# A change to a kernel

A Trainium2 kernel in Tile for eight cores. Each change is traced through the code before it is run; then its result is given, and at the end why.

## The inputs

From the reference program:

~~~python
D_MODEL = 1024
BATCH = 1
SEQ = 2048
DEPTH = 1
HEAD_DIM = 64
ATTN_WIDTH = D_MODEL // 2
CONV_WIDTH = D_MODEL // 4
POOL_WIDTH = D_MODEL // 4
MIX_WIDTH = ATTN_WIDTH + CONV_WIDTH + POOL_WIDTH
N_Q_HEADS = ATTN_WIDTH // HEAD_DIM
N_KV_HEADS = 2
KV_WIDTH = N_KV_HEADS * HEAD_DIM
CONV_K = 3
POOL_WINDOWS = (2, 4, 8, 16)
POOL_GROUP = POOL_WIDTH // len(POOL_WINDOWS)
IN_WIDTH = ATTN_WIDTH + 2 * KV_WIDTH + 3 * CONV_WIDTH + POOL_WIDTH
D_FF = 4 * D_MODEL
WINDOW = 128
BLOCK = 128
N_BUCKETS = 32
MAX_DISTANCE = 128
EPS = 1e-6
NEG = -1e30
kernel_name = "hymba_style_conv_swa_pool_hybrid"
_drawn_inputs = setup_float32
def setup_float32(seed: int = 0) -> dict:
    key = jax.random.key(0)
    ks = jax.random.split(key, 14)
    f32 = jnp.float32
    nrm = lambda k, shape, s: jax.random.normal(k, shape, f32) * s
    return {
        "x": nrm(ks[0], (BATCH, SEQ, D_MODEL), 1.0),
        "norm1": 1.0 + nrm(ks[1], (DEPTH, D_MODEL), 0.02),
        "w_in": nrm(ks[2], (DEPTH, D_MODEL, IN_WIDTH), D_MODEL ** -0.5),
        "conv_w": nrm(ks[3], (DEPTH, CONV_K, CONV_WIDTH), CONV_K ** -0.5),
        "sinks": nrm(ks[4], (DEPTH, N_Q_HEADS), 0.5),
        "pool_w": nrm(ks[5], (DEPTH, len(POOL_WINDOWS), POOL_GROUP, POOL_GROUP), POOL_GROUP ** -0.5),
        "pool_scale": 1.0 + nrm(ks[6], (DEPTH, POOL_WIDTH), 0.02),
        "w_out": nrm(ks[7], (DEPTH, MIX_WIDTH, D_MODEL), MIX_WIDTH ** -0.5),
        "norm2": 1.0 + nrm(ks[8], (DEPTH, D_MODEL), 0.02),
        "w1": nrm(ks[9], (DEPTH, D_MODEL, D_FF), D_MODEL ** -0.5),
        "w2": nrm(ks[10], (DEPTH, D_FF, D_MODEL), D_FF ** -0.5),
        "rel_bias": nrm(ks[11], (N_BUCKETS, N_Q_HEADS), 0.2),
        "final_norm": 1.0 + nrm(ks[12], (D_MODEL,), 0.02),
    }
def setup_float32(seed=0):
    import zlib
    import numpy as np
    out = dict(_drawn_inputs(seed))
    spreads = {}
    factors = {'norm1': 3.039,
     'sinks': 64.0,
     'pool_scale': 30.387,
     'norm2': 13.27,
     'rel_bias': 3.468,
     'final_norm': 8.313}
    for name, (base, spread) in spreads.items():
        noise = np.random.default_rng([zlib.crc32(name.encode()), seed]).standard_normal(out[name].shape)
        drawn = base * np.exp(spread * noise) if base else spread * noise
        out[name] = __import__('jax').numpy.asarray(drawn.astype(out[name].dtype))
    for name, factor in factors.items():
        out[name] = (out[name] * factor).astype(out[name].dtype)
    return out
def setup_inputs():
    return {k: jnp.asarray(v).astype(jnp.bfloat16) for k, v in setup_float32(0).items()}
~~~

## The kernel

This version passes the check below. Lines that stand in the diff are not repeated here, as marked.

~~~python
from contextlib import ExitStack
import ml_dtypes
import numpy as np
import concourse.bass as bass
import concourse.tile as tile
from concourse import mybir
BF = mybir.dt.bfloat16
F32 = mybir.dt.float32
ALU = mybir.AluOpType
ACT = mybir.ActivationFunctionType
AX = mybir.AxisListType
D = 1024
KT = 8
W_IN = 1792
DFF = 4096
FT = 32
EPS = 1e-6
NEG = -1e30
WINS = (2, 4, 8, 16)
def input_shard_spec():
    return {}
def _bucket(dist):
    n = np.maximum(dist, 0)
    nf = np.maximum(n, 1).astype(np.float32)
    large = 16 + (np.log(nf / np.float32(16)) / np.float32(np.log(8.0)) * np.float32(16)).astype(np.int32)
    large = np.minimum(large, 31)
    return np.where(n < 16, n, large)
def _consts():
    bf = ml_dtypes.bfloat16
    ident = np.eye(128, dtype=np.float32)
    flip = ident[::-1]
    pair = np.concatenate([np.concatenate([np.eye(64), np.eye(64)], 1)] * 2, 0).astype(np.float32)
    idj = np.concatenate([ident, flip], axis=1).astype(bf)
    i = np.arange(384)
    dist = 255 - i
    ok = (dist >= 0) & (dist < 128)
    onehot = np.zeros((33, 384), np.float32)
    b = _bucket(np.clip(dist, 0, 127))
    for c in range(384):
        if ok[c]:
            onehot[b[c], c] = 1.0
        else:
            onehot[32, c] = 1.0
    percore = np.zeros((8, 128, 40), np.float32)
    percore[1:, :, 0] = 1.0
    percore[0, :, 1] = NEG
    for blk in range(2):
        for half in range(2):
            w = WINS[blk * 2 + half]
            ps = slice(half * 64, half * 64 + 64)
            percore[:, ps, 2 + blk] = 1.0 / w
            for t in range(16):
                percore[:, ps, 4 + blk * 16 + t] = 1.0 / w
                percore[0, ps, 4 + blk * 16 + t] = 1.0 / min(t + 1, w)
    return idj, onehot.astype(bf), percore, pair
def kernel(tc: tile.TileContext, ins: dict, outs: list) -> None:
    nc = tc.nc
    idj_np, onehot_np, percore_np, pair_np = _consts()
    idj_d = nc.inline_tensor(idj_np, name="c_idj")
    oneh_d = nc.inline_tensor(onehot_np, name="c_onehot")
    pc_d = nc.inline_tensor(percore_np, name="c_percore")
    pair_d = nc.inline_tensor(pair_np, name="c_pair")
    x_d, out_d = ins["x"][0], outs[0][0]
    w_in = ins["w_in"][0]
    w_out = ins["w_out"][0]
    w1 = ins["w1"][0]
    w2 = ins["w2"][0]
    st = ExitStack()
    with st:
        wp = st.enter_context(tc.tile_pool(name="wst", bufs=9))
        pm = st.enter_context(tc.psum_pool(name="pmm", bufs=6))
        ptp = st.enter_context(tc.psum_pool(name="ptp", bufs=2))
        cpp = st.enter_context(tc.tile_pool(name="persist", bufs=1))
        est = ExitStack()
        cp = est.enter_context(tc.tile_pool(name="early", bufs=1))
        sp = est.enter_context(tc.tile_pool(name="work", bufs=2))
        dp = st.enter_context(tc.tile_pool(name="dscr", bufs=1, space=bass.MemoryType.DRAM))
        win = cp.tile([128, KT, W_IN], BF, name="win")
        w_in_r = w_in.rearrange("(k p) n -> p k n", p=128)
        def load_win(lo, hi):
            nc.sync.dma_start(out=win[:, :, lo:hi], in_=w_in_r[:, :, lo:hi])
        rb = cp.tile([33, 8], BF, name="rb")
        nc.vector.memset(rb[:], NEG)
        warm = cp.tile([128, 512], BF, name="warm")
        nc.vector.memset(warm[:], 0.0)
        epsc = cpp.tile([128, 1], F32, name="epsc")
        nc.vector.memset(epsc[:], EPS)
        ones32 = cp.tile([128, 128], F32, name="ones32")
# ... lines 89 to 104 stand in the diff
        flip = idj[:, 128:256]
        g1 = cp.tile([128, KT], BF, name="g1")
        nc.scalar.dma_start(out=g1[:], in_=ins["norm1"][0].rearrange("(k p) -> p k", p=128))
# ... lines 108 to 116 stand in the diff
        cw = cp.tile([128, 2, 3], BF, name="cw")
        for b in range(2):
            nc.sync.dma_start(
                out=cw[:, b, :], in_=ins["conv_w"][0].rearrange("k (b p) -> b p k", b=2)[b]
            )
        load_win(1024, 1280)
        load_win(1280, 1536)
        psl = cp.tile([128, 2], BF, name="psl")
        nc.sync.dma_start(out=psl[:], in_=ins["pool_scale"][0].rearrange("(b p) -> p b", b=2))
        for h in range(2):
            nc.sync.dma_start(
                out=pw[h * 64:h * 64 + 64, :, h * 64:h * 64 + 64],
# ... lines 129 to 159 stand in the diff
        for c in range(8):
# ... lines 161 to 202 stand in the diff
        nc.vector.tensor_tensor(out=rs3[:, 0:1], in0=rs3[:, 0:1], in1=pc[:, 0:1], op=ALU.mult)
        dex = cp.tile([128, 1], F32, name="dex")
        nc.scalar.activation(dex[:], epsc[:], ACT.Exp)
        dg = cp.tile([128, 3, 128], F32, name="dg")
        for b in range(3):
            nc.vector.tensor_scalar(out=dg[:, b, :], in0=ident, scalar1=rs3[:, b:b + 1], scalar2=None, op0=ALU.mult)
        def proj(cols, t0, t1):
            ps = pm.tile([128, t1 - t0], F32, name="mm")
            for k in range(KT):
                nc.tensor.matmul(ps[:], lhsT=win[:, k, cols], rhs=hT[:, k, t0:t1], start=k == 0, stop=k == KT - 1)
            return ps
        psk = proj(slice(512, 640), 0, 384)
        psv = pm.tile([128, 3, 128], F32, name="mm")
        for b in range(3):
            for k in range(KT):
                nc.tensor.matmul(psv[:, b, :], lhsT=hT[:, k, b * 128:b * 128 + 128], rhs=win[:, k, 640:768],
# ... lines 219 to 228 stand in the diff
        nc.vector.tensor_tensor(out=kTn[:], in0=psk[:], in1=rrow[:], op=ALU.mult)
        kTs = cp.tile([128, 384], BF, name="kTs")
        nc.scalar.activation(kTs[64:128, :], kTn[0:64, :], ACT.Copy)
        nc.vector.tensor_copy(out=kTs[0:64, :], in_=kTn[64:128, :])
        kTt = ((kTn, kTs), (kTs, kTn))
        v = cp.tile([128, 3, 128], BF, name="v")
        for b in range(3):
            nc.scalar.activation(v[:, b, :], psv[:, b, :], ACT.Copy, scale=rs3[:, b:b + 1])
        qT = cp.tile([128, 4, 256], BF, name="qT")
        for g2_ in range(2):
            psq = pm.tile([128, 2, 256], F32, name="mm")
            for gi in range(2):
                g = g2_ * 2 + gi
                for k in range(KT):
                    nc.tensor.matmul(psq[:, gi, :], lhsT=win[:, k, g * 128:g * 128 + 128], rhs=hT[:, k, 128:384],
                                     start=k == 0, stop=k == KT - 1)
            nc.vector.tensor_tensor(out=qT[:, g2_ * 2:g2_ * 2 + 2, :], in0=psq[:],
                                    in1=rrow8[:].unsqueeze(1).to_broadcast([128, 2, 256]), op=ALU.mult)
        mixT = cp.tile([128, KT, 256], BF, name="mixT")
        mx = [cp.tile([128, 8], F32, name=f"mx{b}") for b in range(2)]
        sm = [cp.tile([128, 8], F32, name=f"sm{b}") for b in range(2)]
        P = [cp.tile([128, 8, 256], BF, name=f"P{b}") for b in range(2)]
        tb0 = cp.tile([128, 8, 128], BF, name="tb0")
        nsink = cp.tile([128, 8], F32, name="nsink")
        sink32 = cp.tile([128, 8], F32, name="sink32")
        cw32 = cp.tile([128, 2, 3], F32, name="cw32")
        psl32 = cp.tile([128, 2], F32, name="psl32")
        banks, dgs, pTs, po = {}, {}, {}, {}
        def s_pe(b, kv):
            tv = tb[:].rearrange("p (k i r) j -> p k r i j", k=2, i=2)
            t0v = tb0[:].rearrange("p (k i r) j -> p k r i j", k=2, i=2)
            bk = [pm.tile([128, 2, 256], F32, name="mm") for _ in range(2)]
            for r in range(2):
                if b == 0:
                    nc.tensor.matmul(bk[r][:, :, 0:128], lhsT=flip, rhs=t0v[:, kv, r], start=True, stop=False,
                                     skip_group_check=True)
                    nc.tensor.matmul(bk[r][:, :, 128:256], lhsT=flip, rhs=tv[:, kv, r, :, 128:256], start=False,
                                     stop=False, skip_group_check=True)
                else:
                    nc.tensor.matmul(bk[r][:], lhsT=flip, rhs=tv[:, kv, r], start=True, stop=False,
                                     skip_group_check=True)
            for i in range(2):
                for r in range(2):
                    pr = slice(r * 64, r * 64 + 64)
                    nc.tensor.matmul(
                        bk[r][:, i, :], lhsT=qT[pr, kv * 2 + i, b * 128:b * 128 + 128],
                        rhs=kTt[kv][r][pr, b * 128:b * 128 + 256], start=False, stop=i == 1, skip_group_check=True,
                    )
            banks[b, kv] = bk
        def s_max(b, kv):
            hs = slice(kv * 4, kv * 4 + 4)
            for r in range(2):
                h0 = kv * 4 + r * 2
                nc.vector.tensor_reduce(out=mx[b][:, h0:h0 + 2], in_=banks[b, kv][r][:], axis=AX.X, op=ALU.max,
                                        negate=True)
                nc.vector.tensor_tensor(out=mx[b][:, h0:h0 + 2], in0=mx[b][:, h0:h0 + 2], in1=nsink[:, h0:h0 + 2],
                                        op=ALU.min)
        def s_exp(b, kv):
            for h in range(kv * 4, kv * 4 + 4):
                nc.scalar.activation(P[b][:, h, :], banks[b, kv][(h // 2) % 2][:, h % 2, :], ACT.Exp,
                                     bias=mx[b][:, h:h + 1], accum_out=sm[b][:, h:h + 1])
        es_t = {}
        def s_es(b, kv):
# ... lines 292 to 299 stand in the diff
            nc.vector.tensor_tensor(out=smv, in0=smv, in1=es_t[b, kv][:], op=ALU.add)
# ... lines 301 to 309 stand in the diff
            for j in range(2):
                pt = ptp.tile([128, 4, 128], F32, name="pt")
                for g in range(4):
                    nc.tensor.matmul(pt[:, g, :], lhsT=P[b][:, kv * 4 + g, j * 128:j * 128 + 128],
                                     rhs=dgs[b, kv][:, g], start=True, stop=True)
                if j == 0:
                    nc.vector.tensor_copy(out=pT[:, j], in_=pt[:])
# ... lines 317 to 338 stand in the diff
            ut[b] = u
        def conv_fir(b):
            u = ut[b]
            y = sp.tile([128, 256], F32, name="y")
            nc.vector.tensor_scalar(out=y[:], in0=u[:, 0:256], scalar1=cw32[:, b, 0:1], scalar2=None, op0=ALU.mult)
            for i in (1, 2):
                nc.vector.scalar_tensor_tensor(out=y[:], in0=u[:, i:i + 256], scalar=cw32[:, b, i:i + 1], in1=y[:],
                                               op0=ALU.mult, op1=ALU.add)
            nc.gpsimd.tensor_tensor(out=y[:], in0=y[:], in1=rrow[:, 128:384], op=ALU.mult)
            yt[b] = y
        def conv_b(b):
            psb = proj(slice(768 + b * 128, 896 + b * 128), 128, 384)
            nc.vector.tensor_tensor(out=mixT[:, 4 + b, :], in0=psb[:], in1=yt[b][:], op=ALU.mult)
        pt32, pwin, plt = {}, {}, {}
        def pool_p(b):
            c0 = b * 128
            pp = proj(slice(1536 + c0, 1664 + c0), 112, 384)
            p = sp.tile([128, 272], F32, name="p")
            nc.vector.tensor_tensor(out=p[:], in0=pp[:], in1=rrow[:, 112:384], op=ALU.mult)
            pt32[b] = p
        def pool_w(b):
# ... lines 360 to 419 stand in the diff
            for k in ks:
                for n in range(2):
# ... lines 422 to 593 stand in the diff
~~~

## The check

Each version is built for the chip and then run in the instruction-level simulator with its race detector on. The run must end, and the outputs must be finite and agree with the reference within bounds. A version can fail by a data race, a semaphore race, a deadlock, NaN or inf, wrong values, a read of memory that it has not written, or a refusal by the build. The simulator fills memory that was never written with NaN and refuses most reads of bytes that still belong to an earlier tile. Tile gives a tile its slot at its first write; tiles of one tag take their slots in the order in which the code first writes them, while other ready work may be reordered; a deadlock over slots is found when the kernel is built.

## Change 1, to the kernel above

~~~diff
--- before.py
+++ after.py
@@ -89,16 +89,15 @@
         nc.vector.memset(ones32[:], 1.0)
         pw = cp.tile([128, 2, 128], BF, name="pw")
         nc.vector.memset(pw[:], 0.0)
-        load_win(512, 768)
         pid = nc.sync.partition_id()
         xt = cp.tile([128, 3, D], BF, name="xt")
         for b in (1, 2):
             nc.sync.dma_start(out=xt[:, b, :], in_=x_d[bass.ds(pid * 256 + (b - 1) * 128, 128), :])
         nc.sync.dma_start(out=xt[:, 0, :], in_=x_d[bass.ds(((pid + 7) % 8) * 256 + 128, 128), :])
+        load_win(512, 768)
         pc = cp.tile([128, 40], F32, name="pc")
         nc.sync.dma_start(out=pc[:], in_=pc_d[bass.ds(pid, 1), :, :].rearrange("o p c -> (o p) c"))
         load_win(0, 256)
-        load_win(256, 512)
         idj = cp.tile([128, 256], BF, name="idj")
         nc.scalar.dma_start(out=idj[:], in_=idj_d[:, :])
         ident = idj[:, 0:128]
@@ -108,9 +107,24 @@
         nc.gpsimd.dma_start(out=rb[0:32, :], in_=ins["rel_bias"][:, :])
         oneh = cp.tile([33, 384], BF, name="oneh")
         nc.gpsimd.dma_start(out=oneh[:], in_=oneh_d[:, :])
+        mst = ExitStack()
+        ET = mybir.EngineType
+        mst.enter_context(tc.manual_schedule(engines={ET.PE, ET.Activation, ET.DVE, ET.Pool}))
         scr = dp.tile([8, 384], BF, name="scr")
         rsb = cp.tile([8, 384], BF, name="rsb")
         tb = cp.tile([128, 8, 256], BF, name="tb")
+        dsq = cpp.tile([128, 1], F32, name="dsq")
+        nc.scalar.activation(dsq[:], epsc[:], ACT.Sqrt)
+        wps = pm.tile([128, 512], F32, name="mm")
+        for i in range(8):
+            nc.tensor.matmul(wps[:], lhsT=warm[:, 0:128], rhs=warm[:], start=True, stop=True)
+        pb = pm.tile([8, 384], F32, name="mm")
+        nc.tensor.matmul(pb[:], lhsT=rb[:], rhs=oneh[:], start=True, stop=True)
+        nc.vector.tensor_copy(out=rsb[:], in_=pb[:])
+        nc.sync.dma_start(out=scr[:], in_=rsb[:])
+        load_win(256, 512)
+        s = scr[:]
+        nc.sync.dma_start(out=tb[:], in_=bass.AP(s.tensor, s.offset, [[1, 128], [384, 8], [1, 256]]))
         load_win(1536, 1792)
         sinks = cp.tile([128, 8], BF, name="sinks")
         nc.sync.dma_start(out=sinks[:], in_=ins["sinks"][0].partition_broadcast(128))
@@ -129,31 +143,29 @@
                 in_=ins["pool_w"][0].rearrange("(b h) c d -> h c b d", h=2)[h],
             )
         load_win(768, 1024)
-        g2 = cpp.tile([128, KT], BF, name="g2")
-        nc.sync.dma_start(out=g2[:], in_=ins["norm2"][0].rearrange("(k p) -> p k", p=128))
-        xr = cp.tile([128, 2, 512], BF, name="xr")
+        xr = cp.tile([128, 4, 512], BF, name="xr")
         for n in range(2):
             nc.sync.dma_start(
                 out=xr[n * 64:n * 64 + 64, :, :],
-                in_=x_d[bass.ds(pid * 256 + 128, 128), n * 512:n * 512 + 512].rearrange("(s t) c -> t s c", s=2),
+                in_=x_d[bass.ds(pid * 256, 256), n * 512:n * 512 + 512].rearrange("(s t) c -> t s c", s=4),
             )
         wo = cp.tile([128, KT, D], BF, name="wo")
         wo_r = w_out.rearrange("(g p) n -> p g n", p=128)
         for k in (4, 6, 0, 2):
             nc.sync.dma_start(out=wo[:, k:k + 2, :], in_=wo_r[:, k:k + 2, :])
+        g2 = cpp.tile([128, KT], BF, name="g2")
+        nc.sync.dma_start(out=g2[:], in_=ins["norm2"][0].rearrange("(k p) -> p k", p=128))
         pair = cpp.tile([128, 128], F32, name="pair")
         nc.sync.dma_start(out=pair[:], in_=pair_d[:, :])
         w1_r = w1.rearrange("(k p) n -> p k n", p=128)
         w2_r = w2.rearrange("(f p) n -> p f n", p=128)
         w1c, w2c = [], []
-        gfa = cpp.tile([128, D], BF, name="gfa")
         gfb = cpp.tile([128, 512], BF, name="gfb")
         for c in range(8):
             t = wp.tile([128, KT, 512], BF, name=f"w1c{c}", tag="w")
             nc.sync.dma_start(out=t[:], in_=w1_r[:, :, c * 512:(c + 1) * 512])
             w1c.append(t)
             if c == 1:
-                nc.sync.dma_start(out=gfa[:], in_=ins["final_norm"][:].partition_broadcast(128))
                 for n in range(2):
                     nc.sync.dma_start(out=gfb[n * 64:n * 64 + 64, :],
                                       in_=ins["final_norm"][n * 512:n * 512 + 512].partition_broadcast(64))
@@ -161,42 +173,30 @@
             t = wp.tile([128, 4, D], BF, name=f"w2c{c}", tag="w")
             nc.sync.dma_start(out=t[:], in_=w2_r[:, c * 4:(c + 1) * 4, :])
             w2c.append(t)
-        mst = ExitStack()
-        ET = mybir.EngineType
-        mst.enter_context(tc.manual_schedule(engines={ET.PE, ET.Activation, ET.DVE, ET.Pool}))
-        dsq = cpp.tile([128, 1], F32, name="dsq")
-        nc.scalar.activation(dsq[:], epsc[:], ACT.Sqrt)
-        wps = pm.tile([128, 512], F32, name="mm")
-        for i in range(8):
-            nc.tensor.matmul(wps[:], lhsT=warm[:, 0:128], rhs=warm[:], start=True, stop=True)
-        pb = pm.tile([8, 384], F32, name="mm")
-        nc.tensor.matmul(pb[:], lhsT=rb[:], rhs=oneh[:], start=True, stop=True)
-        nc.vector.tensor_copy(out=rsb[:], in_=pb[:])
-        nc.gpsimd.dma_start(out=scr[:], in_=rsb[:])
-        s = scr[:]
-        nc.gpsimd.dma_start(out=tb[:], in_=bass.AP(s.tensor, s.offset, [[1, 128], [384, 8], [1, 256]]))
         hT = cp.tile([128, KT, 384], BF, name="hT")
         def bcast_k(g, k0, kn, n):
             return g[:, k0:k0 + kn].unsqueeze(2).to_broadcast([128, kn, n])
         g1f = cp.tile([128, KT], F32, name="g1f")
         nc.vector.tensor_copy(out=g1f[:], in_=g1[:])
+        ms3 = cp.tile([128, 3], F32, name="ms3")
+        def sq_act(b):
+            junk = sp.tile([128, D], BF, name="junk", bufs=1)
+            nc.scalar.activation(junk[:], xt[:, b, :], ACT.Square, scale=1.0 / 32.0, accum_out=ms3[:, b:b + 1])
+        sq_act(1)
+        KD = 5
         for b in (1, 2, 0):
-            KD = 5 if b == 0 else 6
-            pt = ptp.tile([128, KT, 128], BF, name="pt")
+            ptd = ptp.tile([128, KD, 128], BF, name="pt")
+            pta = pm.tile([128, KT - KD, 128], BF, name="mm")
             for k in range(KT):
-                nc.tensor.transpose(pt[:, k, :], xt[:, b, k * 128:k * 128 + 128], ident)
+                nc.tensor.transpose(ptd[:, k, :] if k < KD else pta[:, k - KD, :], xt[:, b, k * 128:k * 128 + 128], ident)
             ts = slice(b * 128, b * 128 + 128)
-            nc.vector.tensor_tensor(out=hT[:, 0:KD, ts], in0=pt[:, 0:KD], in1=bcast_k(g1, 0, KD, 128), op=ALU.mult)
+            nc.vector.tensor_tensor(out=hT[:, 0:KD, ts], in0=ptd[:], in1=bcast_k(g1, 0, KD, 128), op=ALU.mult)
             for k in range(KD, KT):
-                nc.scalar.activation(hT[:, k, ts], pt[:, k, :], ACT.Copy, scale=g1f[:, k:k + 1])
-        ms3 = cp.tile([128, 3], F32, name="ms3")
-        for b in (1, 2, 0):
-            junk = sp.tile([128, D], BF, name="xb" if b == 0 else "junk", bufs=1)
-            if b == 0:
-                nc.vector.scalar_tensor_tensor(out=junk[:], in0=xt[:, b, :], scalar=1.0 / D, in1=xt[:, b, :],
-                                               op0=ALU.mult, op1=ALU.mult, accum_out=ms3[:, b:b + 1])
-            else:
-                nc.scalar.activation(junk[:], xt[:, b, :], ACT.Square, scale=1.0 / 32.0, accum_out=ms3[:, b:b + 1])
+                nc.scalar.activation(hT[:, k, ts], pta[:, k - KD, :], ACT.Copy, scale=g1f[:, k:k + 1])
+        sq_act(2)
+        xb = sp.tile([128, D], BF, name="xb", bufs=1)
+        nc.vector.scalar_tensor_tensor(out=xb[:], in0=xt[:, 0, :], scalar=1.0 / D, in1=xt[:, 0, :],
+                                       op0=ALU.mult, op1=ALU.mult, accum_out=ms3[:, 0:1])
         rs3 = cp.tile([128, 3], F32, name="rs3")
         nc.scalar.activation(rs3[:], ms3[:], ACT.Sqrt, bias=epsc[:])
         nc.vector.reciprocal(out=rs3[:], in_=rs3[:])
@@ -219,10 +219,10 @@
                                  start=k == 0, stop=k == KT - 1)
         prr = ptp.tile([128, 384], F32, name="pt")
         nc.tensor.matmul(prr[:], lhsT=ones32[:], rhs=dg[:].rearrange("p b t -> p (b t)"), start=True, stop=True)
-        rrow8 = cp.tile([128, 256], F32, name="rrow8")
-        nc.scalar.activation(rrow8[:], prr[:, 128:384], ACT.Copy, scale=0.125)
         rrow = cp.tile([128, 384], F32, name="rrow")
         nc.vector.tensor_copy(out=rrow[:], in_=prr[:])
+        rrow8 = cp.tile([128, 256], F32, name="rrow8")
+        nc.scalar.activation(rrow8[:], rrow[:, 128:384], ACT.Copy, scale=0.125)
         rrow2 = cp.tile([128, 258], F32, name="rrow2")
         nc.gpsimd.tensor_tensor(out=rrow2[:], in0=rrow[:, 126:384], in1=rrow[:, 126:384], op=ALU.mult)
         kTn = cp.tile([128, 384], BF, name="kTn")
@@ -292,8 +292,9 @@
             hs = slice(kv * 4, kv * 4 + 4)
             es = sp.tile([128, 4], F32, name="es")
             nc.vector.tensor_tensor(out=es[:], in0=sink32[:, hs], in1=mx[b][:, hs], op=ALU.add)
-            nc.scalar.activation(es[:], es[:], ACT.Exp)
             es_t[b, kv] = es
+        def s_es_exp(b, kv):
+            nc.scalar.activation(es_t[b, kv][:], es_t[b, kv][:], ACT.Exp)
         def s_norm(b, kv):
             hs = slice(kv * 4, kv * 4 + 4)
             smv = sm[b][:, hs]
@@ -301,9 +302,13 @@
             nc.vector.reciprocal(out=smv, in_=smv)
             d = sp.tile([128, 4, 128], BF, name="dgs")
             dgs[b, kv] = d
-            for g in range(4):
-                nc.vector.tensor_scalar(out=d[:, g], in0=ident, scalar1=sm[b][:, kv * 4 + g:kv * 4 + g + 1],
-                                        scalar2=None, op0=ALU.mult)
+            if b == 0:
+                nc.gpsimd.tensor_tensor(out=d[:], in0=ident.unsqueeze(1).to_broadcast([128, 4, 128]),
+                                        in1=smv.unsqueeze(2).to_broadcast([128, 4, 128]), op=ALU.mult)
+            else:
+                for g in range(4):
+                    nc.vector.tensor_scalar(out=d[:, g], in0=ident, scalar1=sm[b][:, kv * 4 + g:kv * 4 + g + 1],
+                                            scalar2=None, op0=ALU.mult)
         def pt_(b, kv):
             pT = sp.tile([128, 2, 4, 128], BF, name="pT", bufs=4)
             pTs[b, kv] = pT
@@ -317,22 +322,25 @@
                 else:
                     nc.scalar.activation(pT[:, j], pt[:], ACT.Copy)
         def pv(b):
-            po_ = pm.tile([128, 4, 128], F32, name="mm")
-            po[b] = po_
             for kv in range(2):
+                po_ = pm.tile([128, 2, 128], F32, name="mm")
                 for j in range(2):
                     for r in range(2):
-                        nc.tensor.matmul(po_[r * 64:r * 64 + 64, kv * 2:kv * 2 + 2],
+                        nc.tensor.matmul(po_[r * 64:r * 64 + 64, :],
                                          lhsT=v[:, b + j, kv * 64:kv * 64 + 64], rhs=pTs[b, kv][:, j, r * 2:r * 2 + 2],
                                          start=j == 0, stop=j == 1, skip_group_check=True)
-            nc.vector.tensor_copy(out=mixT[:, 0:2, b * 128:b * 128 + 128], in_=po_[:, 0:2])
-            nc.scalar.activation(mixT[:, 2:4, b * 128:b * 128 + 128], po_[:, 2:4], ACT.Copy)
+                dst = mixT[:, kv * 2:kv * 2 + 2, b * 128:b * 128 + 128]
+                if kv == 0:
+                    nc.vector.tensor_copy(out=dst, in_=po_[:])
+                else:
+                    nc.scalar.activation(dst, po_[:], ACT.Copy)
         ut, yt = {}, {}
         def conv_u(b):
             c0 = b * 128
             psc_ = proj(slice(1024 + c0, 1152 + c0), 126, 384)
             cs = sp.tile([128, 258], F32, name="cs", bufs=1)
-            nc.vector.tensor_tensor(out=cs[:], in0=psc_[:], in1=rrow2[:], op=ALU.mult)
+            nc.scalar.activation(cs[:], psc_[:], ACT.Copy)
+            nc.gpsimd.tensor_tensor(out=cs[:], in0=cs[:], in1=rrow2[:], op=ALU.mult)
             psh = proj(slice(1280 + c0, 1408 + c0), 126, 384)
             u = sp.tile([128, 258], F32, name="u", bufs=1)
             nc.vector.tensor_tensor(out=u[:], in0=psh[:], in1=cs[:], op=ALU.mult)
@@ -360,60 +368,29 @@
             cur, w = pt32[b], 1
             top = 4 if b == 0 else 16
             while w < top:
-                nxt = sp.tile([128, 272], F32, name=f"win{w}", bufs=2 if w < 4 else 1)
+                nxt = sp.tile([128, 272], F32, name=f"win{w}", bufs=1)
                 lo = slice(64, 128) if w * 2 == top else slice(0, 128)
+                if w * 2 == top:
+                    nc.scalar.activation(nxt[0:64, 16:272], cur[0:64, 16:272], ACT.Copy)
                 nc.gpsimd.tensor_tensor(out=nxt[lo, w * 2 - 1:272], in0=cur[lo, w * 2 - 1:272],
                                         in1=cur[lo, w - 1:272 - w], op=ALU.add)
-                if w * 2 == top:
-                    pwin[b] = (cur, nxt)
                 cur, w = nxt, w * 2
             p = pt32[b]
             pl = sp.tile([128, 256], BF, name="pl")
             plt[b] = pl
-            t16 = sp.tile([128, 16], F32, name="t16")
-            for h in range(2):
-                hs = slice(h * 64, h * 64 + 64)
-                nc.gpsimd.tensor_tensor(out=t16[hs, :], in0=pwin[b][h][hs, 16:32], in1=pc[hs, 4 + 16 * b:20 + 16 * b],
-                                        op=ALU.mult)
-            nc.gpsimd.tensor_tensor(out=pl[:, 0:16], in0=t16[:], in1=p[:, 16:32], op=ALU.subtract)
-        def pool_f(b):
-            for h in range(2):
-                hs = slice(h * 64, h * 64 + 64)
-                nc.vector.scalar_tensor_tensor(out=plt[b][hs, 16:], in0=pwin[b][h][hs, 32:272],
-                                               scalar=pc[hs, 2 + b:3 + b], in1=pt32[b][hs, 32:272],
-                                               op0=ALU.mult, op1=ALU.subtract)
+            nc.gpsimd.tensor_tensor(out=cur[:, 16:32], in0=cur[:, 16:32], in1=pc[:, 4 + 16 * b:20 + 16 * b], op=ALU.mult)
+            nc.gpsimd.tensor_tensor(out=cur[:, 32:272], in0=cur[:, 32:272],
+                                    in1=pc[:, 2 + b:3 + b].to_broadcast([128, 240]), op=ALU.mult)
+            nc.gpsimd.tensor_tensor(out=pl[:], in0=cur[:, 16:272], in1=p[:, 16:272], op=ALU.subtract)
         def pool_mix(b):
             pq = pm.tile([128, 256], F32, name="mm")
             nc.tensor.matmul(pq[:], lhsT=pw[:, b, :], rhs=plt[b][:], start=True, stop=True)
             nc.scalar.activation(mixT[:, 6 + b, :], pq[:], ACT.Copy, scale=psl32[:, b:b + 1])
-        x2a = cpp.tile([128, D], F32, name="x2a")
-        x2b = cpp.tile([128, 2, 512], F32, name="x2b")
+        x2 = cpp.tile([128, 4, 512], F32, name="x2")
         h2T = cpp.tile([128, KT, 256], BF, name="h2T")
-        pa = []
-        def out_a(ks, first, last):
-            if first:
-                pa.extend(pm.tile([128, 512], F32, name="mm") for _ in range(2))
-            for n in range(2):
-                for k in ks:
-                    nc.tensor.matmul(pa[n][:], lhsT=mixT[:, k, 0:128],
-                                     rhs=wo[:, k, n * 512:n * 512 + 512], start=first and k == ks[0],
-                                     stop=last and k == ks[-1], skip_group_check=True)
-        xb = sp.tile([128, D], BF, name="xb", bufs=1)
-        def fin_a():
-            for n in range(2):
-                ns = slice(n * 512, n * 512 + 512)
-                nc.vector.tensor_tensor(out=x2a[:, ns], in0=pa[n][:], in1=xt[:, 1, ns], op=ALU.add)
-                nc.scalar.activation(xb[:, ns], x2a[:, ns], ACT.Copy)
-        def tr_a():
-            for n in range(2):
-                pt = ptp.tile([128, 4, 128], BF, name="pt")
-                for c in range(4):
-                    nc.tensor.transpose(pt[:, c, :], xb[:, n * 512 + c * 128:n * 512 + c * 128 + 128], ident)
-                nc.vector.tensor_tensor(out=h2T[:, n * 4:n * 4 + 4, 0:128], in0=pt[:], in1=bcast_k(g2, n * 4, 4, 128),
-                                        op=ALU.mult)
         pbk, xbbs = {}, {}
-        def out_b(s_, ks, first, last):
-            t0 = 128 + s_ * 64
+        def out_p(s_, ks, first, last):
+            t0 = s_ * 64
             if first:
                 pbk[s_] = pm.tile([128, 512], F32, name="mm")
             ps = pbk[s_]
@@ -422,172 +399,183 @@
                     nc.tensor.matmul(ps[n * 64:n * 64 + 64, :], lhsT=mixT[:, k, t0:t0 + 64],
                                      rhs=wo[:, k, n * 512:n * 512 + 512], start=first and k == ks[0],
                                      stop=last and k == ks[-1], skip_group_check=True)
-        def fin_b(s_):
-            nc.vector.tensor_tensor(out=x2b[:, s_, :], in0=pbk[s_][:], in1=xr[:, s_, :], op=ALU.add)
+        def fin(s_, direct):
             xbb = sp.tile([128, 512], BF, name="xbb")
-            nc.scalar.activation(xbb[:], x2b[:, s_, :], ACT.Copy)
             xbbs[s_] = xbb
-        def tr_b(s_):
-            t0 = 128 + s_ * 64
+            if direct:
+                nc.vector.tensor_tensor(out=xbb[:], in0=pbk[s_][:], in1=xr[:, s_, :], op=ALU.add)
+            nc.vector.tensor_tensor(out=x2[:, s_, :], in0=pbk[s_][:], in1=xr[:, s_, :], op=ALU.add)
+            if not direct:
+                nc.scalar.activation(xbb[:], x2[:, s_, :], ACT.Copy)
+        def tr(s_):
+            t0 = s_ * 64
             pt = ptp.tile([128, 4, 128], BF, name="pt")
             for c in range(4):
                 nc.tensor.transpose(pt[:, c, :], xbbs[s_][:, c * 128:c * 128 + 128], ident)
             for n in range(2):
                 nc.vector.tensor_tensor(out=h2T[:, n * 4:n * 4 + 4, t0:t0 + 64], in0=pt[:, :, n * 64:n * 64 + 64],
                                         in1=bcast_k(g2, n * 4, 4, 64), op=ALU.mult)
-        pool_p(0)
-        pool_p(1)
-        pool_w(0)
-        conv_u(0)
+        NF = 3
+        fill = []
+        def ffn1(ps, f, t0, t1):
+            for k in range(KT):
+                nc.tensor.matmul(ps[:, t0:t1], lhsT=w1c[f // 4][:, k, (f % 4) * 128:(f % 4) * 128 + 128],
+                                 rhs=h2T[:, k, t0:t1], start=k == 0, stop=k == KT - 1, skip_group_check=True)
         nc.vector.tensor_scalar(out=cw32[:], in0=cw[:], scalar1=1.0, scalar2=None, op0=ALU.mult)
         sinks_p = sinks[:].rearrange("p (k i r) -> p k r i", k=2, i=2)
         nc.vector.tensor_scalar(out=nsink[:].rearrange("p (k r i) -> p k r i", k=2, r=2), in0=sinks_p, scalar1=-1.0,
                                 scalar2=None, op0=ALU.mult)
         nc.vector.tensor_scalar(out=sink32[:], in0=nsink[:], scalar1=-1.0, scalar2=None, op0=ALU.mult)
+        pool_p(0)
         nc.vector.tensor_scalar(out=tb0[:], in0=tb[:, :, 0:128], scalar1=pc[:, 1:2], scalar2=None, op0=ALU.add)
+        pool_p(1)
         s_pe(0, 0)
         s_max(0, 0)
+        s_es(0, 0)
         s_exp(0, 0)
-        conv_fir(0)
-        s_es(0, 0)
-        pool_w(1)
-        conv_u(1)
+        s_es_exp(0, 0)
+        conv_u(0)
+        pool_w(0)
         s_pe(0, 1)
         s_max(0, 1)
+        s_es(0, 1)
         s_exp(0, 1)
+        s_es_exp(0, 1)
+        conv_u(1)
         s_norm(0, 0)
+        conv_fir(0)
+        s_pe(1, 0)
+        s_max(1, 0)
+        s_es(1, 0)
+        s_exp(1, 0)
+        s_es_exp(1, 0)
+        pool_w(1)
+        conv_b(0)
+        s_norm(0, 1)
+        pt_(0, 0)
         conv_fir(1)
-        s_es(0, 1)
-        s_pe(1, 0)
-        conv_b(0)
-        s_max(1, 0)
-        s_exp(1, 0)
-        s_norm(0, 1)
-        s_es(1, 0)
-        conv_b(1)
-        pt_(0, 0)
         s_pe(1, 1)
         s_max(1, 1)
+        s_es(1, 1)
         s_exp(1, 1)
+        s_es_exp(1, 1)
+        conv_b(1)
+        s_norm(1, 0)
         pt_(0, 1)
-        s_norm(1, 0)
-        s_es(1, 1)
         pv(0)
         nc.vector.tensor_scalar(out=psl32[:], in0=psl[:], scalar1=1.0, scalar2=None, op0=ALU.mult)
-        pool_f(0)
-        pool_f(1)
         pool_mix(0)
         pool_mix(1)
+        HI, LO = (4, 5, 6, 7), (0, 1, 2, 3)
+        out_p(0, HI, True, False)
         pt_(1, 0)
-        out_a((4, 5, 6, 7), True, False)
+        out_p(0, LO, False, True)
         s_norm(1, 1)
+        out_p(1, HI, True, False)
         pt_(1, 1)
-        out_a((0, 1, 2, 3), False, True)
+        fin(0, False)
+        out_p(1, LO, False, True)
         pv(1)
-        fin_a()
-        out_b(0, (4, 5, 6, 7, 0, 1, 2, 3), True, True)
-        fin_b(0)
-        tr_a()
-        out_b(1, (4, 5, 6, 7, 0, 1, 2, 3), True, True)
-        fin_b(1)
-        tr_b(0)
-        NF = 3
-        fill = [pm.tile([128, 256], F32, name="mm") for _ in range(NF)]
-        def ffn1(ps, f, t0, t1):
-            for k in range(KT):
-                nc.tensor.matmul(ps[:, t0:t1], lhsT=w1c[f // 4][:, k, (f % 4) * 128:(f % 4) * 128 + 128],
-                                 rhs=h2T[:, k, t0:t1], start=k == 0, stop=k == KT - 1, skip_group_check=True)
+        fin(1, False)
+        out_p(2, HI, True, False)
+        tr(0)
+        out_p(3, HI, True, False)
+        tr(1)
+        out_p(2, LO, False, True)
+        fin(2, True)
+        out_p(3, LO, False, True)
+        fin(3, True)
         for f in range(NF):
-            ffn1(fill[f], f, 0, 192)
-        tr_b(1)
+            fill.append(pm.tile([128, 256], F32, name="mm"))
+            ffn1(fill[f], f, 0, 128)
+        tr(2)
+        for f in range(NF):
+            ffn1(fill[f], f, 128, 192)
+        tr(3)
+        for f in range(NF):
+            ffn1(fill[f], f, 192, 256)
         mst.close()
         est.close()
         cp = st.enter_context(tc.tile_pool(name="late", bufs=1, reuse_waits="tile"))
         sp = st.enter_context(tc.tile_pool(name="work2", bufs=2, reuse_waits="tile"))
         h1T = cp.tile([128, FT, 256], BF, name="h1T")
-        recv = [cp.tile([128, 8, D if t == 0 else 512], BF, name=f"recv{t}") for t in range(3)]
-        mine = [cp.tile([128, D if t == 0 else 512], BF, name=f"mine{t}") for t in range(3)]
+        NR = 5
+        recv = [cp.tile([128, 8, 512 if t < 3 else 256], BF, name=f"recv{t}") for t in range(NR)]
+        mine = [cp.tile([128, 512 if t < 3 else 256], BF, name=f"mine{t}") for t in range(NR)]
         cc = st.enter_context(
-            tc.collective(replica_groups=[list(range(8))], shared_outs=[r[:] for r in recv], sems=3)
+            tc.collective(replica_groups=[list(range(8))], shared_outs=[r[:] for r in recv], sems=NR)
         )
+        mst2 = ExitStack()
+        mst2.enter_context(tc.manual_schedule(engines={ET.PE, ET.Activation, ET.DVE}))
+        msq = cp.tile([128, 4], F32, name="msq")
+        r2 = cp.tile([128, 4], F32, name="r2")
+        junk = sp.tile([128, 512], BF, name="junk")
         for f in range(FT):
             if f < NF:
                 ps = fill[f]
-                ffn1(ps, f, 192, 256)
             else:
                 ps = pm.tile([128, 256], F32, name="mm")
                 ffn1(ps, f, 0, 256)
             r = sp.tile([128, 256], F32, name="r", bufs=3)
             nc.scalar.activation(r[:], ps[:], ACT.Relu)
             nc.vector.tensor_tensor(out=h1T[:, f, :], in0=r[:], in1=r[:], op=ALU.mult)
-        r2a = cp.tile([128, 1], F32, name="r2a")
-        msq = cp.tile([128, 3], F32, name="msq")
-        junk = sp.tile([128, D], BF, name="junk")
-        nc.scalar.activation(junk[:], x2a[:], ACT.Square, scale=1.0 / 32.0, accum_out=msq[:, 0:1])
-        for s_ in range(2):
-            nc.scalar.activation(junk[:, 0:512], x2b[:, s_, :], ACT.Square, scale=1.0 / 32.0,
-                                 accum_out=msq[:, 1 + s_:2 + s_])
-        nc.vector.tensor_scalar(out=r2a[:], in0=msq[:, 0:1], scalar1=EPS, scalar2=None, op0=ALU.add)
-        nc.vector.reciprocal(out=r2a[:], in_=r2a[:])
-        pp2 = ptp.tile([128, 2], F32, name="pt")
-        nc.tensor.matmul(pp2[:], lhsT=pair[:], rhs=msq[:, 1:3], start=True, stop=True)
-        r2b = cp.tile([128, 2], F32, name="r2b")
-        nc.vector.tensor_scalar(out=r2b[:], in0=pp2[:], scalar1=EPS, scalar2=None, op0=ALU.add)
-        nc.vector.reciprocal(out=r2b[:], in_=r2b[:])
+            if 6 <= f < 10:
+                nc.scalar.activation(junk[:], x2[:, f - 6, :], ACT.Square, scale=1.0 / 32.0,
+                                     accum_out=msq[:, f - 6:f - 5])
+            if f == 13:
+                pp2 = ptp.tile([128, 4], F32, name="pt")
+                nc.tensor.matmul(pp2[:], lhsT=pair[:], rhs=msq[:], start=True, stop=True)
+                nc.vector.tensor_scalar(out=r2[:], in0=pp2[:], scalar1=EPS, scalar2=None, op0=ALU.add)
+                nc.vector.reciprocal(out=r2[:], in_=r2[:])
         nc.scalar.activation(dsq[:], epsc[:], ACT.Sqrt)
-        pss = [pm.tile([128, 512], F32, name="mm") for _ in range(2)]
-        for f in range(FT):
-            for n in range(2):
-                nc.tensor.matmul(pss[n][:], lhsT=h1T[:, f, 0:128], rhs=w2c[f // 4][:, f % 4, n * 512:n * 512 + 512],
-                                 start=f == 0, stop=f == FT - 1)
-        ms2 = cp.tile([128, 4], F32, name="ms2")
-        y = sp.tile([128, D], F32, name="y", bufs=1)
-        for n in range(2):
-            ns = slice(n * 512, n * 512 + 512)
-            nc.vector.scalar_tensor_tensor(out=y[:, ns], in0=pss[n][:], scalar=r2a[:], in1=x2a[:, ns],
-                                           op0=ALU.mult, op1=ALU.add)
-            nc.scalar.activation(junk[:, ns], y[:, ns], ACT.Square, scale=1.0 / 32.0, accum_out=ms2[:, n:n + 1])
-        ms = cp.tile([128, 1], F32, name="msa")
-        nc.vector.tensor_tensor(out=ms[:], in0=ms2[:, 0:1], in1=ms2[:, 1:2], op=ALU.add)
-        rs = cp.tile([128, 1], F32, name="rsa")
-        nc.scalar.activation(rs[:], ms[:], ACT.Sqrt, bias=epsc[:])
-        nc.vector.reciprocal(out=rs[:], in_=rs[:])
-        nc.vector.scalar_tensor_tensor(out=mine[0][:], in0=y[:], scalar=rs[:], in1=gfa[:], op0=ALU.mult, op1=ALU.mult)
-        cc.remote_dma_broadcast_einops(recv[0][:], mine[0][:], remote_sem=cc.sems[0], repeat="R p f -> S p R f")
-        for s_ in range(2):
+        ysb = {}
+        def ffn2(s_):
             ps = pm.tile([128, 512], F32, name="mm")
-            t0 = 128 + s_ * 64
+            t0 = s_ * 64
             for f in range(FT):
                 for n in range(2):
                     nc.tensor.matmul(ps[n * 64:n * 64 + 64, :], lhsT=h1T[:, f, t0:t0 + 64],
                                      rhs=w2c[f // 4][:, f % 4, n * 512:n * 512 + 512],
                                      start=f == 0, stop=f == FT - 1, skip_group_check=True)
+                if f == 3 and s_ > 0:
+                    finish(s_ - 1)
             y = sp.tile([128, 512], F32, name="yb")
             mq = sp.tile([128, 2], F32, name="mq")
             for n in range(2):
                 ns = slice(n * 256, n * 256 + 256)
-                nc.vector.scalar_tensor_tensor(out=y[:, ns], in0=ps[:, ns], scalar=r2b[:, s_:s_ + 1], in1=x2b[:, s_, ns],
+                nc.vector.scalar_tensor_tensor(out=y[:, ns], in0=ps[:, ns], scalar=r2[:, s_:s_ + 1], in1=x2[:, s_, ns],
                                                op0=ALU.mult, op1=ALU.add)
                 nc.scalar.activation(junk[:, ns], y[:, ns], ACT.Square, scale=1.0 / 32.0, accum_out=mq[:, n:n + 1])
             yg = sp.tile([128, 512], F32, name="yg")
             nc.vector.tensor_tensor(out=yg[:], in0=y[:], in1=gfb[:], op=ALU.mult)
+            ysb[s_] = (mq, yg)
+        def finish(s_):
+            mq, yg = ysb[s_]
             pq = ptp.tile([128, 1], F32, name="pt")
             for n in range(2):
                 nc.tensor.matmul(pq[:], lhsT=pair[:], rhs=mq[:, n:n + 1], start=n == 0, stop=n == 1)
             rs = sp.tile([128, 1], F32, name="rsb")
             nc.scalar.activation(rs[:], pq[:], ACT.Sqrt, bias=epsc[:])
             nc.vector.reciprocal(out=rs[:], in_=rs[:])
-            nc.vector.tensor_scalar(out=mine[1 + s_][:, 0:256], in0=yg[:, 0:256], scalar1=rs[:], scalar2=None,
-                                    op0=ALU.mult)
-            nc.scalar.activation(mine[1 + s_][:, 256:512], yg[:, 256:512], ACT.Copy, scale=rs[:])
-            cc.remote_dma_broadcast_einops(recv[1 + s_][:], mine[1 + s_][:], remote_sem=cc.sems[1 + s_],
-                                           repeat="R p f -> S p R f")
-        for t in range(3):
+            if s_ < 3:
+                lo, hi = mine[s_][:, 0:256], mine[s_][:, 256:512]
+            else:
+                lo, hi = mine[3][:], mine[4][:]
+            nc.vector.tensor_scalar(out=lo, in0=yg[:, 0:256], scalar1=rs[:], scalar2=None, op0=ALU.mult)
+            nc.scalar.activation(hi, yg[:, 256:512], ACT.Copy, scale=rs[:])
+            for t in ((s_,) if s_ < 3 else (3, 4)):
+                cc.remote_dma_broadcast_einops(recv[t][:], mine[t][:], remote_sem=cc.sems[t], repeat="R p f -> S p R f")
+        for s_ in range(4):
+            ffn2(s_)
+        finish(3)
+        mst2.close()
+        for t in range(NR):
             cc.wait_inc(cc.sems[t], 16, acquire=[recv[t][:]])
-        out_a = out_d.rearrange("(r t p) d -> t p r d", r=8, t=2)
-        nc.sync.dma_start(out=out_a[0], in_=recv[0][:])
-        out_b = out_d.rearrange("(r x t) (n c) -> x n t r c", r=8, x=4, n=2)
-        for s_ in range(2):
+        out_b = out_d.rearrange("(r s t) (n c) -> s n t r c", r=8, s=4, n=2)
+        for t in range(NR):
             for n in range(2):
                 eng = nc.sync if n == 0 else nc.scalar
-                eng.dma_start(out=out_b[2 + s_, n], in_=recv[1 + s_][n * 64:n * 64 + 64])
+                o = out_b[min(t, 3), n]
+                if t >= 3:
+                    o = o[:, :, (t - 3) * 256:(t - 3) * 256 + 256]
+                eng.dma_start(out=o, in_=recv[t][n * 64:n * 64 + 64])
~~~

### Trace

1. Hunks in order.
- Loads: `load_win(512, 768)` moves after `xt`; `load_win(256, 512)` moves later.
- `mst` opens earlier; the `scr` and `tb` DMAs go from gpsimd to sync.
- `xr` becomes [128,4,512]; `g2` moves; `gfa` goes.
- Transposes are split into `ptd` (tag pt) and `pta` (tag mm); `sq_act` is new.
- `rrow8` is read from `rrow`.
- `s_es` is split, giving `s_es_exp`; `s_norm` uses Pool for b == 0.
- `pv` takes one mm tile per kv; `conv_u` evacuates through ACT, then Pool.
- `pool_w` uses bufs=1 for every win tag and finishes on Pool; `pool_f` goes.
- `out_p`, `fin` and `tr` work on four 64-token strips; the main sequence is reordered.
- The tail gets `NR = 5` buffers and sems, a second manual schedule, and `ffn2`/`finish`.

2. Loads. Does the sync queue block itself on `scr`? That DMA needs `rsb`, which needs `pb`, which needs `rb` and `oneh`, both on gpsimd queues, plus the `warm` matmuls. None of these needs a sync load issued after it. `tb` reads `scr` next, as a tracked DRAM tile. No cycle.

3. Strip geometry. `xr[n*64+t, s, c]` holds x row pid*256 + s*64 + t, column n*512 + c. `out_p` writes `ps[n*64:n*64+64, :]` from `mixT[:, k, s_*64 : s_*64+64]`: the same token and column. For s_ = 3, tokens 192..255 fit in 256. The start flag falls on k = 4 in HI, the stop flag on k = 3 in LO. The two n halves lie in different quadrants, so neither first matmul clears the other's bits, by the zero-region rule on the Trainium skill's PSUM page.

4. Transposes. `ptd` is 5·128·2 = 1280 bytes and `pta` 768 bytes, one bank each, with even unit-step runs, so the bf16 pairs are aligned words. Slots k < 5 and k − 5 match the reads `ptd[:]` and `pta[:, k - KD, :]`. The values are placed right.

5. PSUM slots of tag mm (6), in code order: wps 1, pb 2, pta 3–5, psk 6, psv 7, psq 8–9, pool_p 10–11, s_pe(0,0) 12–13, conv_u(0) 14–15, s_pe(0,1) 16–17, conv_u(1) 18–19, s_pe(1,0) 20–21, conv_b(0) 22, s_pe(1,1) 23–24, conv_b(1) 25, pv(0) 26–27, pool_mix 28–29, out_p(0) 30, out_p(1) 31, pv(1) 32–33, out_p(2) 34, out_p(3) 35, fill 36–38. Tile 18 is six after 12, read by `s_exp(0, 0)` earlier; 36 is six after 30, read by `fin(0, False)` earlier; 38 is six after 32, copied in `pv(1)` earlier. Every last reader is written before the first write of the tile six later, so mm gives no cycle.

6. Rotating SBUF tags of `sp` need the same test, because the sequence was reordered.
- es, 2 slots: the third is `s_es(1, 0)`, after `s_norm(0, 0)`; the fourth is after `s_norm(0, 1)`. Clear.
- dgs, 2 slots: `s_norm(1, 0)` comes after `pt_(0, 0)`; `s_norm(1, 1)` after `pt_(0, 1)`. Clear.
- xbb, 2 slots: `fin(2, True)` comes after `tr(0)`, `fin(3, True)` after `tr(1)`. Clear.
- win tags, 1 slot: all reads of `pool_w(0)` stand inside it, before `pool_w(1)`. Clear.
- cs, 1 slot: its last read, the `u` product, is inside `conv_u(0)`. Clear.

7. Tag u, one slot: `u = sp.tile([128, 258], F32, name="u", bufs=1)`. Is the first `u` finished with before the second is written? First write: `nc.vector.tensor_tensor(out=u[:], in0=psh[:], in1=cs[:], op=ALU.mult)` in `conv_u(0)`. Then `ut[b] = u`, and the readers stand in `conv_fir(b)`: `u = ut[b]`, `nc.vector.tensor_scalar(out=y[:], in0=u[:, 0:256], ...)` and two `scalar_tensor_tensor` on `u[:, i:i + 256]`, all on DVE.

Old order: `conv_u(0)`, ..., `conv_fir(0)`, `s_es(0, 0)`, `pool_w(1)`, `conv_u(1)`. The reads came first. New order: `conv_u(0)`, `pool_w(0)`, `s_pe(0, 1)`, ..., `s_es_exp(0, 1)`, `conv_u(1)`, `s_norm(0, 0)`, `conv_fir(0)`. The second tile's first write now stands ahead of the first tile's last reads.

8. Could another slot or another order rescue it? Both tiles carry the same name in the same pool, hence one tag, and `bufs=1` allows one slot. The dictionary keeps the tile objects apart but adds no memory. Both the blocked write and the releasing reads are on `nc.vector`, and `ET.DVE` is in the set of `tc.manual_schedule(engines={ET.PE, ET.Activation, ET.DVE, ET.Pool})`, open from before this point until `mst.close()`. So DVE keeps the written order: the `u` product of `conv_u(1)` waits for the release of u(0); that release waits for the three reads in `conv_fir(0)`; those stand behind the waiting product on the same queue, which the Trainium skill's PSUM page calls strict FIFO for VectorE. The cycle depends on no timing and on no data.

9. Remaining places, briefly. `conv_u`'s Pool product reads SBUF `cs` after ACT left PSUM, so Pool touches no PSUM. In `pool_w(0)` the ACT copy fills `nxt[0:64, 16:272]` at w = 2 and Pool fills rows 64..127 from column 3, so columns 16..271 are all written before `cur[:, 16:32]` is read. `pl` then gets mean minus p as before.

10. Tail. `ffn2(s_)` calls `finish(s_ - 1)` at f == 3; `mq`, `yg` and `yb` have two slots, and the reads of strip s − 1 come before strip s + 1 writes. `msq` columns 0..3 are written at f = 6..9 and read at f = 13. Sems 0..4 each get one broadcast and one `wait_inc` of 16. For t = 4, `min(t, 3)` gives strip 3, columns 256..511 of each half, matching `hi`. Nothing fails here.

11. Weighing. One fault was found: the single slot of tag u is wanted by `conv_u(1)` before `conv_fir(0)` has read it, both in fixed DVE order. It holds on every schedule and is met while slots are assigned, before any simulation. The forecast is a deadlock reported at build.

Verdict before the run: it deadlocks (chance of passing: 3 in 100).

### Result

The version deadlocked.

~~~text
concourse.bass_interp.DeadlockException: Deadlock detected!
Tile u_509 (needed by I-510, InstTensorTensor from kernel.py::346) is waiting for a slot of tag 'u' (without tag= or offset=, a tile's tag is its name) of pool 'work' (bufs=1); all of that tag's slots are held by u_456.
Tile w2c1_210 (needed by I-211, InstDMACopy from kernel.py::174) is waiting for a slot of tag 'w' of pool 'wst' (bufs=9); all of that tag's slots are held by w1c0_190, w1c1_192, w1c2_196, w1c3_198, w1c4_200, w1c5_202, w1c6_204, w1c7_206, w2c0_208.
If the tiles on a line above must be live at the same time, raise bufs= for their tag or give some of them another tag.
Core 0, ins I-213, InstDMACopy from kernel.py::174 deadlocked waiting for instruction I-211, InstDMACopy from kernel.py::174 to start in instruction I-213
Core 0, ins I-215, InstDMACopy from kernel.py::174 deadlocked waiting for instruction I-213, InstDMACopy from kernel.py::174 to start in instruction I-215
Core 0, ins I-511, InstTensorTensor from kernel.py::301 deadlocked waiting for instruction I-510, InstTensorTensor from kernel.py::346 to start in instruction I-511
Core 0, ins I-512, InstReciprocal from kernel.py::302 deadlocked waiting for instruction I-511, InstTensorTensor from kernel.py::301 to complete in instruction I-512
Core 0, ins I-514, InstTensorTensor from kernel.py::306 deadlocked waiting for instruction I-512, InstReciprocal from kernel.py::302 to complete in instruction I-514
Core 0, ins I-516, InstTensorScalarPtr from kernel.py::351 deadlocked waiting for instruction I-512, InstReciprocal from /o
~~~

## Trying a fix

Steps 7 and 8 found this. The first line gives u_509, needed by I-510 at line 346, and u_456 as holder of the only slot of tag u in pool 'work'. The w2c1_210 wait follows from it. Issuing `conv_fir(0)` before `conv_u(1)` frees the slot without more SBUF.

~~~diff
--- before.py
+++ after.py
@@ -442,7 +442,7 @@
         s_exp(0, 1)
         s_es_exp(0, 1)
+        conv_fir(0)
         conv_u(1)
         s_norm(0, 0)
-        conv_fir(0)
         s_pe(1, 0)
         s_max(1, 0)
~~~

The three DVE reads of the first `u` now precede the second write, and they need only `u` and `cw32`, both written earlier. `conv_fir` takes no PSUM tile, so the mm count of step 5 stays, and tag y keeps two slots. No SBUF is added. The remaining risk is a second fault that the deadlock hid, in the new tail or in left-out lines. Chance of passing: 87 in 100.

The patched version passed the check.

The pass confirms that the written order of the reads and the second write was the fault; the patched version was not run on a chip. The patch cures it and keeps the single slot. It gives up part of the new order: the `u` product of `conv_u(1)` and `s_norm(0, 0)` now stand behind `conv_fir(0)`. A second slot for `u` is the other place to mend. The forecast's "need only `u` and `cw32`" leaves out `in1=y[:]`, written just before on DVE.

## Why change 1 failed

The deciding rule comes from the code and the message: one tag, one slot, a fixed engine order. The next tile's first write waits for the previous tile's last read, so that read must not itself stand behind the waiting write. Here both are on DVE, whose order `tc.manual_schedule` fixes, so the read has to be written first. Before the change the written order did this: `conv_fir(0)` stood ahead of `conv_u(1)`, and one slot was enough.

On a chip. The build stops while the instructions are being ordered, so no program exists and nothing reaches a chip.

The trace in hindsight. The forecast was right, by the real cause. Step 7 decided it by setting the new call order against `bufs=1`, and step 8 closed it with the DVE order. Recounted, the mm tiles of step 5 and the strips, banks and byte counts of steps 3 and 4 hold. The result settles that the second `u` could find no other memory. The patched version, which differs only in the place of the `conv_fir(0)` call, bears out that nothing else in steps 2 to 6, 9 and 10 stops the check. No second fault was named, and none showed.

To carry over. When calls are reordered under a manual schedule, take every tag and check that no read of a tile waits, through engine order or data, for the first write of the tile that needs its slot: the next tile with `bufs=1`; with N slots, a later tile for which no other slot of the tag comes free. Where the read and that write share an engine with a fixed order, the read must be written first; on different engines, follow what the read waits for.
